# A change to a kernel

A Trainium2 kernel in raw Bass. Each change is traced through the code before it is run; then its result is given, and at the end why.

## The inputs

From the reference program:

~~~python
D_MODEL = 2048
BATCH = 1
SEQ = 128
DEPTH = 1
DEC_BATCH = 1
DEC_SEQ = 512
PAST_LEN = 128
GRID_W = 64
DN_HEADS = 8
DN_DK = 128
DN_DV = 128
DN_CONV = 5
ML_HEADS = 4
ML_DK = 128
ML_DV = 256
CHUNK = 64
N_EXPERTS = 16
EC_CAPACITY = 2
D_EXPERT = 1024
N_MOD = 6
EPS = 1e-6
DN_QK = DN_HEADS * DN_DK
DN_V = DN_HEADS * DN_DV
ML_QK = ML_HEADS * ML_DK
ML_V = ML_HEADS * ML_DV
DN_CONV_CH = 2 * DN_QK + DN_V
IN_SIZES = (DN_QK, DN_QK, DN_V, DN_V, 2 * DN_HEADS, 2 * DN_HEADS,
            ML_QK, ML_QK, ML_V, ML_V, 2 * ML_HEADS, 2 * ML_HEADS,
            D_MODEL, D_MODEL)
D_IN = sum(IN_SIZES)
kernel_name = 'hybrid_deltanet_mlstm_ec_diffusion_step'
_drawn_inputs = setup_inputs
def setup_inputs(seed: int = 0) -> dict:
    key = jax.random.key(seed)
    ks = iter(jax.random.split(key, 40))
    f32 = jnp.float32
    D = D_MODEL
    def nrm(shape, scale):
        return jax.random.normal(next(ks), shape, f32) * scale
    def gain(shape):
        return 1.0 + nrm(shape, 0.02)
    dt = jnp.exp(jax.random.uniform(next(ks), (DEPTH, 2, DN_HEADS), f32, -6.9, -2.3))
    a_init = jax.random.uniform(next(ks), (DEPTH, 2, DN_HEADS), f32, 1.0, 16.0)
    f_bias = jax.random.uniform(next(ks), (DEPTH, 2, ML_HEADS), f32, 3.0, 6.0)
    return {
        'x_prompt': nrm((BATCH, SEQ, D), 1.0),
        'x_sample': nrm((DEC_BATCH, DEC_SEQ, D), 1.0),
        'state_dn': nrm((DEC_BATCH, DEPTH, 2, DN_HEADS, DN_DK, DN_DV), 0.1),
        'state_ml_c': nrm((DEC_BATCH, DEPTH, 2, ML_HEADS, ML_DK, ML_DV), 0.1),
        'state_ml_n': nrm((DEC_BATCH, DEPTH, 2, ML_HEADS, ML_DK), 0.1),
        'state_ml_m': nrm((DEC_BATCH, DEPTH, 2, ML_HEADS), 0.5),
        'c': nrm((DEC_BATCH, D), 1.0),
        'c_ctx': nrm((D,), 1.0),
        'w_mod': nrm((DEPTH, D, N_MOD * D), 0.5 * D ** -0.5),
        'b_mod': nrm((DEPTH, N_MOD * D), 0.02),
        'pre1_gain': gain((DEPTH, D)),
        'w_in': nrm((DEPTH, D, D_IN), D ** -0.5),
        'b_in': nrm((DEPTH, D_IN), 0.02),
        'dn_conv_w': nrm((DEPTH, DN_CONV, DN_CONV_CH), DN_CONV ** -0.5),
        'dn_a_log': jnp.log(a_init),
        'dn_dt_bias': dt + jnp.log(-jnp.expm1(-dt)),
        'dn_onorm': gain((DEPTH, DN_DV)),
        'ml_i_bias': nrm((DEPTH, 2, ML_HEADS), 0.1),
        'ml_f_bias': f_bias,
        'ml_onorm': gain((DEPTH, ML_HEADS, ML_DV)),
        'w_up_a': nrm((DEPTH, DN_V, D), DN_V ** -0.5),
        'w_up_b': nrm((DEPTH, ML_V, D), ML_V ** -0.5),
        'w_out': nrm((DEPTH, D, D), D ** -0.5),
        'post1_gain': gain((DEPTH, D)),
        'pre2_gain': gain((DEPTH, D)),
        'w_router': nrm((DEPTH, D, N_EXPERTS), D ** -0.5),
        'w_gate': nrm((DEPTH, N_EXPERTS, D, D_EXPERT), D ** -0.5),
        'w_up': nrm((DEPTH, N_EXPERTS, D, D_EXPERT), D ** -0.5),
        'w_down': nrm((DEPTH, N_EXPERTS, D_EXPERT, D), D_EXPERT ** -0.5),
        'post2_gain': gain((DEPTH, D)),
    }
def setup_inputs(seed=0):
    import zlib
    import numpy as np
    out = dict(_drawn_inputs(seed))
    spreads = {}
    factors = {'state_ml_c': 2.963,
     'state_ml_n': 4.22,
     'state_ml_m': 2.889,
     'ml_onorm': 4.866,
     'post1_gain': 3.479,
     'post2_gain': 8.0}
    for name, (base, spread) in spreads.items():
        noise = np.random.default_rng([zlib.crc32(name.encode()), seed]).standard_normal(out[name].shape)
        drawn = base * np.exp(spread * noise) if base else spread * noise
        out[name] = jnp.asarray(drawn.astype(out[name].dtype))
    for name, factor in factors.items():
        out[name] = (out[name] * factor).astype(out[name].dtype)
    return out
~~~

## The kernel

This version passes the check below. Parts that the changes do not touch are left out, as marked.

~~~python
from contextlib import ExitStack
import numpy as np
import concourse.bass as bass
from concourse import mybir
ALU = mybir.AluOpType
ACT = mybir.ActivationFunctionType
F32 = mybir.dt.float32
F32R = mybir.dt.float32r
U32 = mybir.dt.uint32
AX = mybir.AxisListType
P = 128
D = 2048
KT = D // P
NP_TOK, NS_TOK = 128, 512
T = NP_TOK + NS_TOK
TT = T // P
GRID_W = 64
ROWS = NS_TOK // GRID_W
H_DN, H_ML, DV_ML = 8, 4, 256
N_EXP, F_EXP = 16, 1024
CAP_P, CAP_S = 2 * NP_TOK // N_EXP, 2 * NS_TOK // N_EXP
CAP = CAP_P + CAP_S
# ... lines 23 to 67 left out
        self.sem = sem
# ... lines 69 to 77 left out
def h4(ap):
    return ap.rearrange("p (h n) -> p h n", h=4)
# ... lines 80 to 86 left out
def phase_modulation(nc, k):
    with ExitStack() as mem:
        def sb(name, shape):
            return mem.enter_context(nc.sbuf_tensor(name, shape, F32))
# ... lines 91 to 102 left out
        landed = [k.sem(f"wmod_landed{b}") for b in range(2)]
        PAIRS = N_MOD_TILES // 8
        def interleaved(eng, mod_pair, x_before=None, x_after=None):
# ... lines 106 to 113 left out
        with nc.Block() as block:
# ... lines 115 to 131 left out
            def _(pe):
# ... lines 133 to 151 left out
                def turn_x(t):
                    pe.wait_ge(s["x_normed"], t + 2)
                    pe.wait_ge(s["hT_written"], t + 1)
                    for kk in range(KT):
                        mm = pe.transpose(k.bank[kk // 4][:, (kk % 4) * P:(kk % 4 + 1) * P],
                                          xn[:, kk * P:(kk + 1) * P], k.ident)
                    mm.then_inc(s["x_turned"], 1)
# ... lines 159 to 214 left out
def phase_first_norm(nc, k):
    shifted, high = k.sem("h_shifted"), k.sem("h_high")
    with nc.Block() as block:
# ... lines 218 to 223 left out
        def _(dve):
            def low(kk):
                dve.wait_ge(high, kk + 1)
                dve.tensor_tensor(k.h_lo[:, kk, :], k.hT[:, kk, :], k.h_hi[:, kk, :].bitcast(F32), ALU.subtract)
# ... lines 228 to 235 left out
def phase_projection(nc, k):
    with ExitStack() as mem:
        def sb(name, shape, dt=F32):
            return mem.enter_context(nc.sbuf_tensor(name, shape, dt))
        w = sb("win_ring", [P, 4, KT, P])
        w_hi, w_lo = ([sb(f"{n}{b}", [P, KT, P], F32R) for b in range(2)] for n in ("win_hi", "win_lo"))
        RAW = T + 8
        CV = T + 4
# ... lines 244 to 254 left out
        landed = [k.sem(f"win_landed{u}") for u in range(4)]
        stored = [k.sem(f"proj_stored{b}") for b in range(2)]
        bank = [[k.bank[2 * b], k.bank[2 * b + 1]] for b in range(2)]
        with nc.Block() as block:
            @block.gpsimd
            def _(pool):
                def load(i, u):
                    pool.wait_ge(s["win_low"], i * 4 + u + 1)
                    pool.dma_start(w[:, u], k.d_win[bass.ds(i * 4 + u, 1)].rearrange("a p k n -> p (a k) n")
                                   ).then_inc(landed[u], 16)
# ... lines 265 to 270 left out
                pe.sem_inc(s["ones"], 1)
# ... lines 272 to 308 left out
            def _(act):
                act.sem_inc(s["evac"], 2)
                act.sem_inc(s["silu"], 1)
                act.sem_inc(s["root"], 1)
                def high(i, base, u):
                    v = base + u
                    act.wait_ge(landed[v % 4], i * 16 + 16 * (v // 4 + 1))
                    act.activation(w_hi[v % 2][:], w[:, v % 4], ACT.Copy).then_inc(s["win_high"], 1)
# ... lines 317 to 324 left out
                def silu(n, out):
                    act.wait_ge(s["conv"], n + 3)
                    act.activation(out[:, 0:NP_TOK], cv[:, 0:NP_TOK], ACT.Silu)
                    act.activation(out[:, NP_TOK:T], cv[:, S_CV:S_CV + NS_TOK], ACT.Silu).then_inc(s["silu"], 1)
# ... lines 329 to 399 left out
            def _(dve):
# ... lines 401 to 403 left out
                def low(i, base, u):
                    v = base + u
                    dve.wait_ge(s["win_high"], i * 4 + (v + 1))
                    dve.tensor_tensor(w_lo[v % 2][:], w[:, v % 4], w_hi[v % 2][:].bitcast(F32), ALU.subtract
                                      ).then_inc(s["win_low"], 1)
                def convolve(i, base, u):
# ... lines 410 to 412 left out
                    for j in range(5):
                        tap = k.chan[:, bass.ds(n * 5 + (V_CONV + j), 1)]
                        src = raw[(base + u) % 2][:, j:j + CV]
# ... lines 416 to 481 left out
def phase_gates(nc, k):
    with ExitStack() as mem:
        def sb(name, shape):
            return mem.enter_context(nc.sbuf_tensor(name, shape, F32))
# ... lines 486 to 549 left out
def phase_deltanet(nc, k):
    with ExitStack() as mem:
        def sb(name, shape):
            return mem.enter_context(nc.sbuf_tensor(name, shape, F32))
# ... lines 554 to 562 left out
        landed = [k.sem(f"dn_landed{d}") for d in range(2)]
# ... lines 564 to 574 left out
        with nc.Block() as block:
            @block.sync
            def _(sp):
                for q, d, h0 in QUADS:
                    sp.dma_start(S[1][q][:], k.d_sdn[d, h0:h0 + 4].rearrange("h p n -> p h n")).then_inc(state_in, 16)
                def load(step, tiles, _):
                    for d in range(2):
                        if not isinstance(step, int):
                            sp.wait_ge(used[d], step * 2)
                        sp.dma_start(staged[d][:], k.d_proj.rearrange("m p t -> p m t")[
                            :, 0:24, bass.ds(tiles[d] * P, P)]).then_inc(landed[d], 16)
# ... lines 586 to 606 left out
            def _(pe):
# ... lines 608 to 620 left out
                def body(step, tiles, x):
# ... lines 622 to 662 left out
            def _(act):
                def body(step, tiles, x):
                    for q, d, h0 in QUADS:
                        A[q].wait_filled(act, step, "kT")
                        act.activation(ktok[q][:], h4(A[q].t[:]), ACT.Copy).then_inc(A[q].emptied, 1)
                        B[q].wait_filled(act, step, "vT")
                        act.activation(vtok[q][:], h4(B[q].t[:]), ACT.Copy).then_inc(B[q].emptied, 1)
                    for q, d, h0 in QUADS:
                        A[q].wait_filled(act, step, "G")
                        for h in range(4):
                            c = d * 8 + h0 + h
                            ex = act.activation(DT[q][:, h, :], A[q].t[:, h * P:(h + 1) * P], ACT.Exp,
                                                bias=col(k.nG[:], tiles[d], c, c + 1))
                        ex.then_inc(A[q].emptied, 1)
                    for s in LEVELS[1:]:
                        for q, d, h0 in QUADS:
                            A[q].wait_filled(act, step, f"XT{s}")
                            act.activation(XT[q][:], h4(A[q].t[:]), ACT.Copy).then_inc(A[q].emptied, 1)
                    for q, d, h0 in QUADS:
                        A[q].wait_filled(act, step, "P")
                        for h in range(4):
                            c = d * 8 + h0 + h
                            act.activation(vn[q][:, h, :], A[q].t[:, h * P:(h + 1) * P], ACT.Copy,
                                           scale=col(k.beta[:], tiles[d], c, c + 1))
                            ex = act.activation(vs[q][:, h, :], A[q].t[:, h * P:(h + 1) * P], ACT.Copy,
                                                scale=col(k.bw[:], tiles[d], c, c + 1))
                        ex.then_inc(A[q].emptied, 1)
                steps(act, body)
            @block.vector
            def _(dve):
                dve.wait_ge(zeroed, 1)
                dve.wait_ge(state_in, 64)
                def body(step, tiles, x):
                    for q, d, h0 in QUADS:
# ... lines 697 to 706 left out
                        dve.tensor_tensor(sc[q][:], h4(B[q].t[:]), DT[q][:], ALU.mult).then_inc(B[q].emptied, 1)
# ... lines 708 to 715 left out
                    for n, s in enumerate(LEVELS[1:], 1):
# ... lines 717 to 720 left out
                        for q, d, h0 in QUADS:
                            B[q].wait_filled(dve, step, f"XY{s}")
                            xs = sources(X[q][:].rearrange("p h n -> p (h n)"), s, d)
                            dve.tensor_tensor(xs, xs, B[q].t[:, 0:2 * P].rearrange("p (b s) -> p b s", s=s),
                                              ALU.subtract).then_inc(B[q].emptied, 1)
# ... lines 726 to 760 left out
                    if x == 0:
                        dve.sem_inc(prompt_done, 4)
# ... lines 763 to 765 left out
def phase_mlstm(nc, k):
    DA = DV_ML + 1
    with ExitStack() as mem:
        def sb(name, shape):
            return mem.enter_context(nc.sbuf_tensor(name, shape, F32))
# ... lines 771 to 781 left out
        bank = [{f: Bank(k.bank[4 * d + n], k.sem(f"ml{f}_filled{d}"), k.sem(f"ml{f}_emptied{d}"), M_FILLS[f])
                 for n, f in enumerate("ABCD")} for d in range(2)]
        landed = [k.sem(f"ml_landed{d}") for d in range(2)]
        sems = ("ready", "dgC", "dgM", "max", "expo", "scalars", "kw", "nu", "den")
        s = [{n: k.sem(f"ml_{n}{d}") for n in sems} for d in range(2)]
        state_in, state_out, prompt_done = k.sem("ml_state_in"), k.sem("ml_state_out"), k.sem("ml_prompt_done")
# ... lines 788 to 795 left out
        with nc.Block() as block:
            @block.sync
            def _(sp):
# ... lines 799 to 803 left out
                def load(step, tiles, _):
                    for d in range(2):
                        if not isinstance(step, int):
                            bank[d]["A"].wait_filled(sp, step + -1, "NP3")
                        sp.dma_start(staged[d][:], k.d_proj.rearrange("m p t -> p m t")[
                            :, T_MLQ:T_MLQ + 16, bass.ds(tiles[d] * P, P)]).then_inc(landed[d], 16)
# ... lines 810 to 819 left out
            def _(pool):
# ... lines 821 to 826 left out
                def body(step, tiles, _):
                    for d in range(2):
                        if not isinstance(step, int):
                            bank[d]["D"].wait_filled(pool, step + -1, "Cbc")
                        pool.tensor_tensor(dg[d][:], all_heads(k.ident), per_head(gate(k.ci, tiles, d), P), ALU.mult
                                           ).then_inc(s[d]["dgC"], 1)
                steps(pool, body)
            @block.tensor
            def _(pe):
                pe.wait_ge(s[0]["ready"], 1)
                def body(step, tiles, x):
                    for d in range(2):
                        b = bank[d]
                        pe.wait_ge(landed[d], step * 16 + 16)
# ... lines 841 to 850 left out
                        b["D"].wait_free(pe, step, "Cbc")
# ... lines 852 to 855 left out
                        mm.then_inc(b["D"].filled, 1)
# ... lines 857 to 863 left out
                    for d in range(2):
                        b = bank[d]
                        pe.wait_ge(s[d]["dgM"], step + 1)
                        b["D"].wait_free(pe, step, "Mbc")
# ... lines 868 to 871 left out
                        mm.then_inc(b["D"].filled, 1)
# ... lines 873 to 897 left out
            def _(act):
                act.wait_ge(s[0]["ready"], 1)
                def body(step, tiles, x):
                    for d in range(2):
                        b = bank[d]
                        b["A"].wait_filled(act, step, "kT")
                        if not isinstance(step, int):
                            act.wait_ge(s[d]["kw"], step)
                        act.activation(ktok[d][:], h4(b["A"].t[:]), ACT.Copy).then_inc(b["A"].emptied, 1)
                        for n, f in enumerate("BC"):
                            b[f].wait_filled(act, step, ("v01", "v23")[n])
                            act.activation(vtok[d][:, 2 * n:2 * n + 2, 0:DV_ML],
                                           b[f].t[:].rearrange("p (h n) -> p h n", h=2), ACT.Copy
                                           ).then_inc(b[f].emptied, 1)
                    for d in range(2):
                        b = bank[d]
                        b["D"].wait_filled(act, step, "Mbc")
                        if not isinstance(step, int):
                            act.wait_ge(s[d]["scalars"], step)
                        act.activation(nMl[d][:].unsqueeze(2), h4(b["D"].t[:])[:, :, END[d]:END[d] + 1], ACT.Copy)
                        for h in range(4):
                            act.activation(ET[d][:, h, :], b["D"].t[:, h * P:(h + 1) * P], ACT.Exp,
                                           bias=gate(k.ci, tiles, d, h))
                        act.drain().then_inc(b["D"].emptied, 1)
                    for d in range(2):
                        act.wait_ge(s[d]["expo"], step + 1)
                        for t4 in (inter, enm, carry, wS):
                            act.activation(t4[d][:], t4[d][:], ACT.Exp)
                        act.drain().then_inc(s[d]["scalars"], 1)
                    for h in range(4):
                        for d in range(2):
                            fq = "BC"[h % 2]
                            bank[d][fq].wait_filled(act, step, f"NQ{h}")
                            act.activation(nu[d][:, h, :], bank[d][fq].t[:, 0:DA], ACT.Copy,
                                           scale=inter[d][:, h:h + 1]).then_inc(bank[d][fq].emptied, 1)
                steps(act, body)
            @block.vector
            def _(dve):
# ... lines 936 to 939 left out
                def body(step, tiles, x):
                    for d in range(2):
                        b = bank[d]
                        b["D"].wait_filled(dve, step, "Cbc")
                        dve.tensor_reduce(mx[d][:], h4(b["D"].t[:]), AX.X, ALU.max).then_inc(b["D"].emptied, 1)
# ... lines 945 to 954 left out
                    for d in range(2):
                        b = bank[d]
                        b["D"].wait_emptied(dve, step, "Mbc")
# ... lines 958 to 1003 left out
                    if x == 0:
                        dve.sem_inc(prompt_done, 1)
                steps(dve, body)
def phase_branch_outputs(nc, k):
    with ExitStack() as mem:
        def sb(name, shape):
            return mem.enter_context(nc.sbuf_tensor(name, shape, F32))
# ... lines 1011 to 1014 left out
        gate_in = [k.sem("z_in"), k.sem("mo_in")]
        gated, meaned, rooted, scaled, turned, read = (k.sem(n) for n in ("bo_gated", "bo_meaned", "bo_rooted",
# ... lines 1017 to 1019 left out
        with nc.Block() as block:
# ... lines 1021 to 1025 left out
            def _(act):
# ... lines 1027 to 1029 left out
                for b, f in enumerate((ACT.Silu, ACT.Sigmoid)):
                    act.wait_ge(gate_in[b], 16)
                    act.activation(gate[b][:], gate[b][:], f).then_inc(gated, 1)
            @block.vector
            def _(dve):
# ... lines 1035 to 1049 left out
                dve.wait_ge(gated, 2)
                n = 0
                for b in range(2):
                    y = (k.yaT, k.ybT)[b]
                    for t in range(TT):
                        for half in range(2):
                            bank = k.bank[n % 8]
                            dve.wait_ge(turned, n + 1)
                            for j in range(4):
                                c = 4 * half + j
                                gain = k.chan[:, V_DNG:V_DNG + 1] if b == 0 else k.chan[:, V_MLG + c:V_MLG + c + 1]
                                src = bank[:, j * P:(j + 1) * P]
                                if b == 1 and t > 0:
                                    w0, wn = (t - 1) * (P // ROWS), P // ROWS
                                    src = src.rearrange("p (c r) -> p c r", r=ROWS)
# ... lines 1065 to 1088 left out
def phase_merge(nc, k):
    with ExitStack() as mem:
        def sb(name, shape, dt=F32):
            return mem.enter_context(nc.sbuf_tensor(name, shape, dt))
# ... lines 1093 to 1095 left out
        w_hi, w_lo = ([sb(f"{n}{b}", [P, KT, P], F32R) for b in range(2)] for n in ("merge_w_hi", "merge_w_lo"))
        gt = [sb(f"merge_gates{b}", [P, 2, T]) for b in range(2)]
        gated = [sb(f"merge_gated_{j}", [P, T]) for j in "ab"]
        s = {n: k.sem(n) for n in ("w_high", "w_low", "y_high", "y_low", "merge_summed", "merge_sig", "merge_read",
                                   "merged", "out_read")}
        landed = [k.sem(f"merge_landed{u}") for u in range(2)]
        gates_in = [k.sem(f"merge_gates_in{u}") for u in range(2)]
# ... lines 1103 to 1109 left out
        with nc.Block() as block:
            @block.sync
            def _(sp):
                for src, base in ((k.d_wup, 0), (k.d_wout, KT)):
                    with sp.Fori(0, KT // 2) as i:
                        for u in range(2):
                            sp.wait_ge(s["w_low"], i * 2 + (base + u + 1))
                            sp.dma_start(w[:, u], src[bass.ds(i * 2 + u, 1)].rearrange("a p k n -> p (a k) n")
                                         ).then_inc(landed[u], 16)
# ... lines 1119 to 1159 left out
            def _(act):
                act.sem_inc(s["out_read"], 2)
                def high(i, base, u):
                    if isinstance(i, int):
                        act.wait_ge(landed[u], 16 * ((base + u) // 2 + 1))
                    else:
                        act.wait_ge(landed[u], i * 16 + 16 * (base // 2 + 1))
                    act.activation(w_hi[u][:], w[:, u], ACT.Copy).then_inc(s["w_high"], 1)
                def split_y(first):
                    for kk in range(KT):
                        if first:
                            act.wait_ge(s["merged"], kk + 1)
                        act.activation(y_hi[:, kk, :], y[:, kk, :], ACT.Copy).then_inc(s["y_high"], 1)
# ... lines 1173 to 1199 left out
            def _(dve):
                dve.sem_inc(s["w_low"], 2)
                dve.sem_inc(s["merge_read"], 2)
                def low(i, base, u):
                    dve.wait_ge(s["w_high"], i * 2 + (base + u + 1))
                    dve.tensor_tensor(w_lo[u][:], w[:, u], w_hi[u][:].bitcast(F32), ALU.subtract
                                      ).then_inc(s["w_low"], 1)
                def split_y(first):
                    for kk in range(KT):
                        dve.wait_ge(s["y_high"], first + kk + 1)
                        dve.tensor_tensor(y_lo[:, kk, :], y[:, kk, :], y_hi[:, kk, :].bitcast(F32), ALU.subtract
                                          ).then_inc(s["y_low"], 1)
                def merge_tile(i, base, u):
# ... lines 1213 to 1221 left out
                    dve.tensor_tensor(y[:].rearrange("p m t -> p (m t)")[:, bass.ds(n * T, T)], gated[0][:],
                                      gated[1][:], ALU.add).then_inc(s["merged"], 1)
# ... lines 1224 to 1238 left out
def phase_residual_router(nc, k):
    with ExitStack() as mem:
        def sb(name, shape):
            return mem.enter_context(nc.sbuf_tensor(name, shape, F32))
# ... lines 1243 to 1249 left out
        s = {n: k.sem(n) for n in ("rr_w", "rr_sq_even", "rr_sq_odd", "rr_xT_turned", "rr_xT", "rr_sum", "rr_root", "rr_rr", "rr_x1", "rr_h2", "rr_turned",
                                   "rr_copied", "rr_logits", "rr_sub", "rr_exp", "rr_aff", "rr_affT")}
        stored = [k.sem(f"rr_stored{b}") for b in range(2)]
        x_in = [k.sem(f"rr_x_in{b}") for b in range(2)]
        src = (k.y2T, k.xT)
        order = [(what, t) for what in range(2) for t in range(TT)]
        with nc.Block() as block:
# ... lines 1257 to 1320 left out
            def _(act):
                for r in range(2):
                    for kk in range(0, KT, 2):
# ... lines 1324 to 1327 left out
                        act.activation(sq[kk % 4][:], src[r][:, kk, :], ACT.Square).then_inc(s["rr_sq_even"], 1)
# ... lines 1329 to 1390 left out
def phase_choice(nc, k):
    with ExitStack() as mem:
# ... lines 1393 to 1396 left out
        chosen, turned, zeroed, y_zeroed = (k.sem(n) for n in ("chosen", "choice_turned", "zero_made", "y_zeroed"))
        g2_out = k.sem("g2_out")
        with nc.Block() as block:
# ... lines 1400 to 1415 left out
            def _(dve):
                for lo, hi, s0, cap in ((0, NP_TOK, 0, CAP_P), (NP_TOK, T, CAP_P, CAP_S)):
                    v = k.affT[:, lo:hi]
# ... lines 1419 to 1424 left out
                        dve.match_replace(v, val[:, a:b], v, MASKED_ROW)
                        dve.drain()
                dve.tensor_copy(indf[:], ind[:])
                dve.drain()
                dve.tensor_scalar(indf[:, CAP_P:CAP], indf[:, CAP_P:CAP], float(NP_TOK), None, ALU.add)
                dve.drain().then_inc(chosen, 1)
                dve.wait_ge(turned, 1)
                dve.tensor_copy(k.gateT[:], k.bank[0][0:CAP, 0:N_EXP])
                dve.tensor_copy(k.idx[:], k.bank[0][0:CAP, N_EXP:2 * N_EXP])
            @block.tensor
            def _(pe):
                pe.wait_ge(chosen, 1)
                pe.transpose(k.bank[0][0:CAP, 0:N_EXP], val[:], k.ident[0:N_EXP, 0:N_EXP])
# ... lines 1438 to 1473 stand in the diff
                    pool.indirect_dma_start(xe[b][:], None, k.d_h2[:, :],
                                            bass.IndirectOffsetOnAxis(ap=k.idx[:, e_col:e_col + 1], axis=0)
                                            ).then_inc(s[f"xe_landed{b}"], 16)
                pool.sem_inc(s["rows_free"], 2)
# ... lines 1478 to 1563 stand in the diff
        def sb(name, shape):
            return mem.enter_context(nc.sbuf_tensor(name, shape, F32))
        row = [sb(f"g2_row{c}", [P, D]) for c in range(2)]
        y = [sb(f"y_in{b}", [P, D]) for b in range(2)]
        x1 = [sb(f"x1_in{b}", [P, D]) for b in range(2)]
        sq = sb("y_sq", [P, D])
        ms = [sb(f"y_ms{b}", [P, 1]) for b in range(2)]
        rs = [sb(f"y_rs{b}", [P, 1]) for b in range(2)]
        rows_in, summed, rooted, done = (k.sem(n) for n in ("g2_rows_in", "y_summed", "y_rooted", "y_done"))
        landed = [k.sem(f"y_landed{b}") for b in range(2)]
        stored = [k.sem(f"out_stored{b}") for b in range(2)]
        with nc.Block() as block:
            @block.sync
            def _(sp):
                for t in range(TT):
# ... lines 1579 to 1582 left out
                    sp.dma_start(y[b][:], k.d_y[t * P:(t + 1) * P, :]).then_inc(landed[b], 16)
                    sp.dma_start(x1[b][:], k.d_x1[t * P:(t + 1) * P, :]).then_inc(landed[b], 16)
                    if t < 2:
                        sp.dma_start(row[t][:], k.d_g2[t:t + 1, :].to_broadcast([P, D])).then_inc(rows_in, 16)
# ... lines 1587 to 1595 left out
            def _(act):
                for t in range(TT):
                    b = t % 2
                    act.wait_ge(landed[b], 32 * (t // 2 + 1))
# ... lines 1600 to 1605 left out
                    act.activation(rs[b][:], ms[b][:], ACT.Sqrt, bias=k.eps, scale=1.0 / D).then_inc(rooted, 1)
# ... lines 1607 to 1618 left out
def build(nc, ins, outs):
    with ExitStack() as ctx:
# ... lines 1621 to 1628 left out
        def sb(stack, name, shape, dt=F32):
            return stack.enter_context(nc.sbuf_tensor(name, shape, dt))
# ... lines 1631 to 1633 left out
        k.bank = [ctx.enter_context(nc.psum_tensor(f"bank{b}", [P, 512], F32)) for b in range(8)]
# ... lines 1635 to 1640 left out
        k.gateT = sb(ctx, "gateT", [CAP, N_EXP])
        k.idx = sb(ctx, "idx", [CAP, N_EXP], U32)
        k.ident = k.const[:, C_ID:C_ID + P]
        k.tri = [k.const[:, C_TRI + d * P:C_TRI + (d + 1) * P] for d in range(2)]
        k.neg = [k.const[:, C_NEG + d * P:C_NEG + (d + 1) * P] for d in range(2)]
        k.ones = k.const[:, C_ONES:C_ONES + P]
# ... lines 1647 to 1650 left out
        with ExitStack() as front:
# ... lines 1652 to 1654 left out
                    k.hT = sb(inner, "hT", [P, KT, T])
# ... lines 1656 to 1668 left out
            k.y2T = back.enter_context(nc.sbuf_tensor("y_parts", [P, KT, T], F32, side="right"))
# ... lines 1670 to 1673 left out
            k.xT = sb(back, "xT", [P, KT, T])
# ... lines 1675 to 1678 left out
def constants():
    c = np.zeros((P, N_CONST), np.float32)
    j, i = np.meshgrid(np.arange(P), np.arange(P), indexing="ij")
    c[:, C_ID:C_ID + P] = j == i
    for d, ok in enumerate((j <= i, j >= i)):
        c[:, C_TRI + d * P:C_TRI + (d + 1) * P] = ok
        c[:, C_NEG + d * P:C_NEG + (d + 1) * P] = np.where(ok, 0.0, NEG)
    c[:, C_ONES:C_ONES + P] = 1.0
    for n, s in enumerate(LEVELS):
        same = j // (2 * s) == i // (2 * s)
        low, high = (j // s) % 2, (i // s) % 2
        for d in range(2):
            mask = same & (low == d) & (high == 1 - d)
            if s == 1:
                c[:, C_LEV + d * P:C_LEV + (d + 1) * P] = mask
            a = C_CMP + (2 * n + d) * (P // 2)
            c[:, a:a + P // 2] = mask.T[:, (np.arange(P) // s) % 2 == d]
    return c
# ... lines 1697 to 1702 stand in the diff
    f = np.float32
    w_in, b_in = x["w_in"][0], x["b_in"][0]
    cuts = np.cumsum([0, 1024, 1024, 1024, 1024, 16, 16, 512, 512, 1024, 1024, 8, 8, 2048, 2048])
    names = ("dq", "dk", "dv", "dz", "db", "da", "mq", "mk", "mv", "mo", "mi", "mf", "ga", "gb")
    part = {n: slice(cuts[i], cuts[i + 1]) for i, n in enumerate(names)}
    order = ("dq", "dk", "dv", "mq", "mk", "mv", "dz", "mo", "ga", "gb")
    gates = ("db", "da", "mi", "mf")
    w_gates = np.concatenate([w_in[:, part[n]] for n in gates] + [np.zeros((D, P - 48), f)], 1)
    w_tiles = np.concatenate([tiles_of(w_in[:, part[n]]) for n in order] + [tiles_of(w_gates)])
    chan = np.zeros((P, N_CHAN), f)
    cond = np.stack([x["c_ctx"], x["c"][0]], 1)
    chan[:, V_COND:V_BMOD] = cond.reshape(KT, P, 2).transpose(1, 0, 2).reshape(P, 2 * KT)
    chan[:, V_BMOD:V_PRE1] = channels(x["b_mod"][0])
    for at, n in ((V_PRE1, "pre1_gain"), (V_POST1, "post1_gain"), (V_PRE2, "pre2_gain"), (V_POST2, "post2_gain")):
        chan[:, at:at + KT] = channels(x[n][0])
    chan[:, V_BIN:V_CONV - 1] = np.concatenate([channels(b_in[part[n]]) for n in order], 1)
    chan[0:48, V_CONV - 1] = np.concatenate([b_in[part[n]] for n in gates])
    chan[:, V_CONV:V_L2S] = x["dn_conv_w"][0].reshape(5, 24, P).transpose(2, 1, 0).reshape(P, 120)
    chan[:, V_L2S:V_L2S + 8], chan[:, V_L2S + 8:V_L2S + 16] = float(P), 1.0
    chan[:, V_L2B:V_L2B + 8], chan[:, V_L2B + 8:V_L2B + 16] = P * EPS, EPS
    chan[:, V_DNG] = x["dn_onorm"][0]
    chan[:, V_MLG:V_MLG + 8] = channels(x["ml_onorm"][0].reshape(-1))
    row = np.concatenate([x["dn_dt_bias"].reshape(-1), x["ml_f_bias"].reshape(-1), x["ml_i_bias"].reshape(-1),
                          x["dn_a_log"].reshape(-1), x["state_ml_m"].reshape(-1)])
    return {
        "d_const": constants(), "d_chan": chan, "d_rowp": np.ascontiguousarray(np.broadcast_to(row, (P, N_ROWP))),
        "d_x": np.concatenate([x["x_prompt"][0], x["x_sample"][0]]),
        "d_wmod": tiles_of(x["w_mod"][0]), "d_win": w_tiles,
        "d_sdn": x["state_dn"][0, 0], "d_smc": x["state_ml_c"][0, 0], "d_smn": x["state_ml_n"][0, 0],
# ... lines 1732 to 1739 stand in the diff
         ("o_smn", (2, H_ML, P)), ("o_smm", (2, H_ML))]
def kernel(**inputs):
    import concourse.bacc as bacc
    from concourse.bass_utils import run_bass_kernel_spmd
    arrays = lay_out({n: np.asarray(a) for n, a in inputs.items()})
    nc = bacc.Bacc("TRN2", target_bir_lowering=False, num_devices=1)
    ins = {n: nc.dram_tensor(n, a.shape, F32, kind="ExternalInput").ap() for n, a in arrays.items()}
    outs = {n: nc.dram_tensor(n, shape, F32, kind="ExternalOutput").ap() for n, shape in _OUTS}
    build(nc, ins, outs)
    r = run_bass_kernel_spmd(nc, [arrays], core_ids=[0]).results[0]
    return (r["o_yp"][None], r["o_ys"][None], r["o_sdn"][None, None], r["o_smc"][None, None],
            r["o_smn"][None, None], r["o_smm"][None, None])
~~~

## The check

Each version is built for the chip and then run in the instruction-level simulator with its race detector on. The run must end, and the outputs must be finite and agree with the reference within bounds. A version can fail by a data race, a semaphore race, a deadlock, NaN or inf, wrong values, a read of memory that it has not written, or a refusal by the build. The simulator fills memory that was never written with NaN and refuses most reads of bytes that still belong to an earlier tile.

## Change 1, to the kernel above

~~~diff
--- before.py
+++ after.py
@@ -1438,36 +1438,50 @@
                 pe.transpose(k.bank[0][0:CAP, N_EXP:2 * N_EXP], indf[:], k.ident[0:N_EXP, 0:N_EXP]
                              ).then_inc(turned, 1)
 def phase_experts(nc, k):
-    NW = 24
-    NSLOT = 12
+    NW, NSLOT, NSPLIT = 24, 8, 4
+    NGU = 16
     FT = F_EXP // P
     DC = 256
+    HALF = 512
     with ExitStack() as mem:
-        def sb(name, shape):
-            return mem.enter_context(nc.sbuf_tensor(name, shape, F32))
-        w = sb("expert_ring", [P, NSLOT, KT, P])
+        def sb(name, shape, dt=F32):
+            return mem.enter_context(nc.sbuf_tensor(name, shape, dt))
+        w = sb("expert_ring", [P, NSLOT, D])
+        w_hi, w_lo = ([sb(f"{n}{r}", [P, 4, HALF], F32R) for r in range(NSPLIT)] for n in ("expert_hi", "expert_lo"))
         xe = [sb(f"xe{b}", [CAP, D]) for b in range(2)]
-        xT = sb("xeT", [P, KT, CAP])
-        sg = sb("silu_gate", [P, 2, CAP])
+        x_hi, x_lo = (sb(n, [P, KT, P], F32R) for n in ("xeT_hi", "xeT_lo"))
+        sg = sb("silu_gate", [CAP, HALF])
+        hr = sb("hidden_rows", [CAP, HALF])
         hT = sb("hiddenT", [P, FT, CAP])
         ye = [sb(f"ye{b}", [CAP, D]) for b in range(2)]
-        s = {n: k.sem(n) for n in ("xe_landed0", "xe_landed1", "xe_turned", "xeT_copied", "w_used", "silu_done",
-                                   "hidden", "ye_done", "scattered", "rows_free")}
+        s = {n: k.sem(n) for n in ("xe_landed0", "xe_landed1", "xe_turned", "x_high", "x_low", "x_padded",
+                                   "we_high", "we_low", "we_used", "down_used", "silu_done", "hidden", "h_turned",
+                                   "h_copied", "ye_done", "scattered", "rows_free")}
         landed = [k.sem(f"we_landed{j}") for j in range(NSLOT)]
+        gate_bank, up_bank = k.bank[0:2], k.bank[2:4]
+        x_bank, h_bank, down_bank = k.bank[4:6], k.bank[4], k.bank[6:8]
+        def experts(eng, body):
+            with eng.Fori(0, N_EXP // 2 - 1) as i:
+                for b in range(2):
+                    body(i, b, True)
+            for b in range(2):
+                body(N_EXP // 2 - 1, b, b == 0)
         with nc.Block() as block:
             @block.sync
             def _(sp):
                 with sp.Fori(0, N_EXP) as e:
                     for j in range(NW):
-                        sp.wait_ge(s["w_used"], e * NW + (j + 1))
-                        if j < 16:
-                            src = (k.d_wgate, k.d_wup_e)[j % 2][bass.ds(e * FT + j // 2, 1)]
-                            sp.dma_start(w[:, j % NSLOT], src.rearrange("a p k n -> p (a k) n")
-                                         ).then_inc(landed[j % NSLOT], 16)
+                        if j < NSLOT:
+                            sp.wait_ge(s["down_used"], e * 8 + (j + 1))
                         else:
-                            src = k.d_wdown[bass.ds(e * 8 + (j - 16), 1)]
-                            sp.dma_start(w[:, j % NSLOT].rearrange("p k n -> p (k n)"),
-                                         src.rearrange("a p k n -> p (a k n)")).then_inc(landed[j % NSLOT], 16)
+                            sp.wait_ge(s["we_low"], e * NGU + (j - NSLOT + 1))
+                        if j < NGU:
+                            half, which, part = j // 8, j // 4 % 2, j % 4
+                            src = (k.d_wgate, k.d_wup_e)[which][bass.ds(e * 8 + (4 * half + part), 1)]
+                        else:
+                            src = k.d_wdown[bass.ds(e * 8 + (j - NGU), 1)]
+                        sp.dma_start(w[:, j % NSLOT], src.rearrange("a p k n -> p (a k n)")
+                                     ).then_inc(landed[j % NSLOT], 16)
             @block.gpsimd
             def _(pool):
                 def gather(e_col, b):
@@ -1478,86 +1492,160 @@
                 for e in range(2):
                     gather(e, e)
                 for e in range(N_EXP):
+                    if e + 2 < N_EXP:
+                        pool.wait_ge(s["xe_turned"], 4 * e + 4)
+                        gather(e + 2, e % 2)
                     pool.wait_ge(s["ye_done"], 4 * e + 4 + 2)
                     if e > 0:
                         pool.wait_ge(s["scattered"], 16 * e)
                         pool.sem_inc(s["rows_free"], 1)
                     pool.indirect_dma_start(k.d_y[:, :], bass.IndirectOffsetOnAxis(ap=k.idx[:, e:e + 1], axis=0),
                                             ye[e % 2][:], None, compute_op=ALU.add).then_inc(s["scattered"], 16)
-                    if e + 2 < N_EXP:
-                        pool.wait_ge(s["xe_turned"], 4 * e + 4)
-                        gather(e + 2, e % 2)
                 pool.wait_ge(s["scattered"], 16 * N_EXP)
-            def experts(eng, body):
-                with eng.Fori(0, N_EXP // 2) as i:
-                    for b in range(2):
-                        body(i, b)
+            def wait_landed(eng, i, b, j):
+                eng.wait_ge(landed[j % NSLOT], i * 96 + (48 * b + 16 * (j // NSLOT + 1)))
             @block.tensor
             def _(pe):
-                pe.sem_inc(s["w_used"], NSLOT)
-                def body(i, b):
-                    def arrived(j):
-                        pe.wait_ge(landed[j % NSLOT], i * 64 + (32 * b + 16 * (j // NSLOT) + 16))
-                    pe.wait_ge(s[f"xe_landed{b}"], i * 16 + 16)
+                pe.sem_inc(s["down_used"], NSLOT)
+                def turn_x(i, b):
+                    pe.wait_ge(s[f"xe_landed{b % 2}"], i * 16 + (16 * (b // 2) + 16))
                     for r in range(4):
-                        pe.wait_ge(s["xeT_copied"], i * 8 + (4 * b + r + 1))
+                        if r >= 2:
+                            pe.wait_ge(s["x_low"], i * 8 + (4 * b + r - 1))
                         for j in range(4):
                             kk = 4 * r + j
-                            mm = pe.transpose(k.bank[r % 2][:, j * P:j * P + CAP], xe[b][:, kk * P:(kk + 1) * P],
-                                              k.ident[0:CAP, 0:CAP])
+                            mm = pe.transpose(x_bank[r % 2][:, j * P:j * P + CAP],
+                                              xe[b % 2][:, kk * P:(kk + 1) * P], k.ident[0:CAP, 0:CAP])
                         mm.then_inc(s["xe_turned"], 1)
-                    pe.wait_ge(s["xeT_copied"], i * 8 + (4 * b + 4 + 2))
-                    for f in range(FT):
-                        pe.wait_ge(s["hidden"], i * 16 + (8 * b + f + 1))
-                        for g in range(2):
-                            j = 2 * f + g
-                            arrived(j)
-                            for kk in range(KT):
-                                mm = pe.matmul(k.bank[2 + 2 * (f % 2) + g][:, 0:CAP], w[:, j % NSLOT, kk, :],
-                                               xT[:, kk, :], start=(kk == 0), stop=(kk == KT - 1))
-                            mm.then_inc(s["w_used"], 1)
-                    pe.wait_ge(s["hidden"], i * 16 + (8 * b + 8 + 2))
+                def turn_hidden(i, b, c):
+                    pe.wait_ge(s["hidden"], i * 4 + (2 * b + c + 3))
+                    pe.wait_ge(s["h_copied"], i * 4 + (2 * b + c + 1))
+                    for f in range(4):
+                        mm = pe.transpose(h_bank[:, f * P:f * P + CAP], hr[:, f * P:(f + 1) * P],
+                                          k.ident[0:CAP, 0:CAP])
+                    mm.then_inc(s["h_turned"], 1)
+                def body(i, b, more):
+                    pe.wait_ge(s["x_low"], i * 8 + (4 * b + 4))
+                    for j in range(NGU):
+                        c, which, part = j // 8, j // 4 % 2, j % 4
+                        out = (gate_bank, up_bank)[which][c]
+                        if j % 8 == 0:
+                            pe.wait_ge(s["hidden"], i * 4 + (2 * b + c + 1))
+                        pe.wait_ge(s["we_low"], i * (2 * NGU) + (NGU * b + j + 1))
+                        for q in range(4):
+                            kk = 4 * part + q
+                            hi, lo = w_hi[j % NSPLIT][:, q, :], w_lo[j % NSPLIT][:, q, :]
+                            pe.matmul(out[:], x_hi[:, kk, :], hi, start=(kk == 0), stop=False)
+                            pe.matmul(out[:], x_hi[:, kk, :], lo, start=False, stop=False)
+                            mm = pe.matmul(out[:], x_lo[:, kk, :], hi, start=False, stop=(kk == KT - 1))
+                        mm.then_inc(s["we_used"], 1)
+                        if j == 9:
+                            turn_hidden(i, b, 0)
+                    turn_hidden(i, b, 1)
                     for c in range(8):
-                        j = 16 + c
-                        arrived(j)
-                        wd = w[:, j % NSLOT].rearrange("p k n -> p (k n)").rearrange("p (k n) -> p k n", n=DC)
+                        if c == 4 and more:
+                            turn_x(i, b + 1)
+                        j = NGU + c
+                        wait_landed(pe, i, b, j)
+                        wd = w[:, j % NSLOT].rearrange("p (k n) -> p k n", n=DC)
                         if c % 2 == 0:
                             pe.wait_ge(s["ye_done"], i * 8 + (4 * b + c // 2 + 1))
                         for kk in range(FT):
-                            mm = pe.matmul(k.bank[6 + c // 2 % 2][0:CAP, (c % 2) * DC:(c % 2 + 1) * DC],
+                            if c == 0 and kk % 4 == 0:
+                                pe.wait_ge(s["h_copied"], i * 4 + (2 * b + kk // 4 + 2))
+                            mm = pe.matmul(down_bank[c // 2 % 2][0:CAP, (c % 2) * DC:(c % 2 + 1) * DC],
                                            hT[:, kk, :], wd[:, kk, :], start=(kk == 0), stop=(kk == FT - 1))
-                        mm.then_inc(s["w_used"], 1)
+                        mm.then_inc(s["down_used"], 1)
+                pe.wait_ge(s["x_padded"], 1)
+                turn_x(0, 0)
                 experts(pe, body)
             @block.scalar
             def _(act):
-                act.sem_inc(s["xeT_copied"], 2)
-                def body(i, b):
+                act.sem_inc(s["h_copied"], 1)
+                def high(i, b, j):
+                    wait_landed(act, i, b, j)
+                    if not (isinstance(i, int) and i == 0 and b == 0 and j < NSPLIT):
+                        act.wait_ge(s["we_used"], i * (2 * NGU) + (NGU * b + j + 1 - NSPLIT))
+                    act.activation(w_hi[j % NSPLIT][:], w[:, j % NSLOT].rearrange("p (k n) -> p k n", n=HALF), ACT.Copy
+                                   ).then_inc(s["we_high"], 1)
+                def x_high(i, b):
                     for r in range(4):
                         act.wait_ge(s["xe_turned"], i * 8 + (4 * b + r + 1))
-                        act.activation(xT[:, 4 * r:4 * r + 4, :], h4(k.bank[r % 2][:])[:, :, 0:CAP], ACT.Copy
-                                       ).then_inc(s["xeT_copied"], 1)
-                    for f in range(FT):
-                        act.wait_ge(s["w_used"], i * 48 + (24 * b + NSLOT + 2 * f + 1))
-                        act.wait_ge(s["hidden"], i * 16 + (8 * b + f + 1))
-                        act.activation(sg[:, f % 2, :], k.bank[2 + 2 * (f % 2)][:, 0:CAP], ACT.Silu
-                                       ).then_inc(s["silu_done"], 1)
+                        act.activation(x_hi[:, 4 * r:4 * r + 4, 0:CAP], h4(x_bank[r % 2][:])[:, :, 0:CAP], ACT.Copy
+                                       ).then_inc(s["x_high"], 1)
+                def silu(i, b, c):
+                    act.wait_ge(s["we_used"], i * (2 * NGU) + (NGU * b + 8 * c + 4))
+                    act.wait_ge(s["hidden"], i * 4 + (2 * b + c + 2))
+                    act.activation(sg[:], gate_bank[c][0:CAP, :], ACT.Silu).then_inc(s["silu_done"], 1)
+                def copy_hidden(i, b, c):
+                    act.wait_ge(s["h_turned"], i * 4 + (2 * b + c + 2))
+                    act.activation(hT[:, 4 * c:4 * c + 4, :], h4(h_bank[:])[:, :, 0:CAP], ACT.Copy
+                                   ).then_inc(s["h_copied"], 1)
+                def body(i, b, more):
+                    for j in range(NGU):
+                        if j in (3, 11):
+                            silu(i, b, j // 8)
+                        if j == 15:
+                            copy_hidden(i, b, 1)
+                        if j + NSPLIT < NGU:
+                            high(i, b, j + NSPLIT)
+                        elif more:
+                            high(i, b + 1, j + NSPLIT - NGU)
+                        if j == 9:
+                            copy_hidden(i, b, 0)
+                    if more:
+                        x_high(i, b + 1)
+                for j in range(NSPLIT):
+                    high(0, 0, j)
+                act.wait_ge(s["x_padded"], 1)
+                x_high(0, 0)
                 experts(act, body)
             @block.vector
             def _(dve):
                 dve.sem_inc(s["hidden"], 2)
+                dve.sem_inc(s["h_turned"], 1)
                 dve.sem_inc(s["ye_done"], 2)
-                def body(i, b):
-                    for f in range(FT):
-                        dve.wait_ge(s["silu_done"], i * 16 + (8 * b + f + 1))
-                        dve.wait_ge(s["w_used"], i * 48 + (24 * b + NSLOT + 2 * f + 2))
-                        dve.tensor_tensor(hT[:, f, :], k.bank[3 + 2 * (f % 2)][:, 0:CAP], sg[:, f % 2, :], ALU.mult
-                                          ).then_inc(s["hidden"], 1)
+                ones = k.ones[:, CAP:P].unsqueeze(1).to_broadcast([P, KT, P - CAP])
+                for x in (x_hi, x_lo):
+                    dve.tensor_tensor(x[:, :, CAP:P], ones, ones, ALU.subtract)
+                dve.drain().then_inc(s["x_padded"], 1)
+                def low(i, b, j):
+                    dve.wait_ge(s["we_high"], i * (2 * NGU) + (NGU * b + j + 1))
+                    dve.tensor_tensor(w_lo[j % NSPLIT][:], w[:, j % NSLOT].rearrange("p (k n) -> p k n", n=HALF),
+                                      w_hi[j % NSPLIT][:].bitcast(F32), ALU.subtract).then_inc(s["we_low"], 1)
+                def x_low(i, b):
+                    for r in range(4):
+                        dve.wait_ge(s["x_high"], i * 8 + (4 * b + r + 1))
+                        dve.tensor_tensor(x_lo[:, 4 * r:4 * r + 4, 0:CAP], h4(x_bank[r % 2][:])[:, :, 0:CAP],
+                                          x_hi[:, 4 * r:4 * r + 4, 0:CAP].bitcast(F32), ALU.subtract
+                                          ).then_inc(s["x_low"], 1)
+                def hidden(i, b, c):
+                    dve.wait_ge(s["silu_done"], i * 4 + (2 * b + c + 1))
+                    dve.wait_ge(s["we_used"], i * (2 * NGU) + (NGU * b + 8 * c + 8))
+                    dve.wait_ge(s["h_turned"], i * 4 + (2 * b + c + 1))
+                    dve.tensor_tensor(hr[:], up_bank[c][0:CAP, :], sg[:], ALU.mult).then_inc(s["hidden"], 1)
+                def gated(i, b, c):
+                    dve.wait_ge(s["down_used"], i * 16 + (8 * b + 2 * c + 2 + NSLOT))
+                    dve.tensor_scalar(ye[b][:, c * 512:(c + 1) * 512], down_bank[c % 2][0:CAP, :],
+                                      k.gateT[:, bass.ds(i * 2 + b, 1)], None, ALU.mult).then_inc(s["ye_done"], 1)
+                def body(i, b, more):
+                    for j in range(NGU):
+                        if j in (7, 15):
+                            hidden(i, b, j // 8)
+                        if j + NSPLIT < NGU:
+                            low(i, b, j + NSPLIT)
+                        elif more:
+                            low(i, b + 1, j + NSPLIT - NGU)
                     dve.wait_ge(s["rows_free"], i * 2 + (b + 1))
-                    for c in range(4):
-                        dve.wait_ge(s["w_used"], i * 48 + (24 * b + NSLOT + 16 + 2 * c + 2))
-                        dve.tensor_scalar(ye[b][:, c * 512:(c + 1) * 512], k.bank[6 + c % 2][0:CAP, :],
-                                          k.gateT[:, bass.ds(i * 2 + b, 1)], None, ALU.mult
-                                          ).then_inc(s["ye_done"], 1)
+                    gated(i, b, 0)
+                    gated(i, b, 1)
+                    if more:
+                        x_low(i, b + 1)
+                    gated(i, b, 2)
+                    gated(i, b, 3)
+                for j in range(NSPLIT):
+                    low(0, 0, j)
+                x_low(0, 0)
                 experts(dve, body)
 def phase_final(nc, k):
     with ExitStack() as mem:
@@ -1697,6 +1785,10 @@
 def tiles_of(w, width=P):
     kk, n = w.shape
     return np.ascontiguousarray(w.reshape(kk // P, P, n // width, width).transpose(2, 1, 0, 3))
+def halves_of(w):
+    e, kk, n = w.shape
+    w = w.reshape(e, kk // (4 * P), 4, P, n // 512, 512)
+    return np.ascontiguousarray(w.transpose(0, 4, 1, 3, 2, 5)).reshape(-1, P, 4, 512)
 def channels(v):
     return v.reshape(-1, P).T
 def lay_out(x):
@@ -1732,8 +1824,7 @@
         "d_wup": np.concatenate([tiles_of(x["w_up_a"][0]), tiles_of(x["w_up_b"][0])], 2),
         "d_wout": tiles_of(x["w_out"][0]),
         "d_wrouter": np.ascontiguousarray(x["w_router"][0].reshape(KT, P, N_EXP).transpose(1, 0, 2)),
-        "d_wgate": np.concatenate([tiles_of(w) for w in x["w_gate"][0]]),
-        "d_wup_e": np.concatenate([tiles_of(w) for w in x["w_up"][0]]),
+        "d_wgate": halves_of(x["w_gate"][0]), "d_wup_e": halves_of(x["w_up"][0]),
         "d_wdown": np.concatenate([tiles_of(w, 256) for w in x["w_down"][0]]),
     }
 _OUTS = [("o_yp", (NP_TOK, D)), ("o_ys", (NS_TOK, D)), ("o_sdn", (2, H_DN, P, P)), ("o_smc", (2, H_ML, P, DV_ML)),
~~~

### Trace

1. Hunks in order.
- `phase_experts` constants: `NSLOT` 12 to 8, `NSPLIT = 4`, `NGU = 16`, `HALF = 512`.
- Buffers: ring `[P, 8, D]`, four `w_hi` and four `w_lo` in F32R, `x_hi`/`x_lo` padded to 128 columns, `sg`, `hr`, `hT`; a new semaphore set; banks 0-1 gate, 2-3 up, 4-5 x, 4 hidden, 6-7 down.
- SP: loads gated by `down_used` (j < 8) or `we_low` (j >= 8).
- Pool: the gather for expert e+2 moves ahead of the scatter of e.
- PE: x is stationary, three matmuls per k tile, `turn_hidden`, and `turn_x` for the next expert inside the down loop.
- ACT: `high`, `silu`, `copy_hidden`, `x_high`, with the splits running four tiles ahead.
- DVE: padding, `low`, `hidden`, `gated`, `x_low`, same lead.
- Host: `halves_of` lays out gate and up weights.

2. Space. Ring 8 x 8192 = 64 KiB, splits 8 x 8192 = 64 KiB, `xe` 16, `x_hi` and `x_lo` 16, `ye` 16, `sg` and `hr` 4, `hT` 2.5: about 182.5 KiB. The Trainium skill's SBUF page gives about 208 KiB usable. The constants have 128+256+256+128 columns plus the level masks, under 8 KiB, and the other resident tensors are partly in left-out lines. The total cannot be formed exactly, but nothing printed carries it near the limit.

3. Host layout. `halves_of` for one expert reshapes to (4, 4, P, 2, 512) and transposes to (half, part, P, q, n), so the row is `e*8 + 4*half + part`. SP reads `e * 8 + (4 * half + part)`. PE uses `kk = 4 * part + q`. These agree.

4. Operands and padding. Each gate or up matmul writes 512 fp32 columns, one 2 KiB bank, and has 128 stationary columns. Columns 80..127 of `x_hi` and `x_lo` are written by DVE as ones minus ones before `x_padded`; ACT and PE wait for it. The other columns come from `x_high` and `x_low`, and PE waits `x_low >= 4` before its first matmul. Nothing unwritten is read here.

5. Ring reuse. Is a slot overwritten while still needed? Load 8 into slot 0 waits `we_low >= 1`; that `low` follows `we_high`, so both readers of load 0 are done. Load 16 waits `we_low >= 9`. Load 0 of expert 1 waits `down_used >= 1*8 + 1 = 9`. `pe.sem_inc(s["down_used"], NSLOT)` supplies 8, so 9 needs down chunk 0 of expert 0, the reader of load 16 in slot 0. The reuse is safe.

6. First trip of ACT. The prologue does `high` 0..3 and `x_high(0, 0)`. In body j = 0..3 come `high` 4..7, whose `we_used` thresholds are 1..4; at j = 3 `silu(0)` waits `we_used >= 4` and `hidden >= 2`, met by PE tile 3 and the initial 2. At j = 9, `high` 13 waits `we_used >= 10`, then `copy_hidden(0)` waits `h_turned >= 2`. PE turns hidden half 0 after tile 9, after `hidden >= 3`, which DVE gives at its j = 7. That passes, and `h_copied` becomes 1 + 1 = 2. At j = 11 `silu(1)` waits `we_used >= 12`: PE tile 11 needs `we_low >= 12`, given at DVE j = 7 after `hidden(0)`. `high` 15 follows. All of this moves forward.

7. Does ACT get past j = 12? There `j + NSPLIT = 16` is not below `NGU`, and `more` is True, so `high(i, b + 1, j + NSPLIT - NGU)` is `high(0, 1, 0)`. Its first line is `wait_landed(act, 0, 1, 0)`: `landed[0] >= 0*96 + (48*1 + 16*1) = 64`. Slot 0 gets loads 0, 8 and 16 of expert 0, 48 in all. The fourth increment of 16 is load 0 of expert 1, which by step 5 needs `down_used >= 9`.

8. What does down chunk 0 of expert 0 need? PE reaches it after `turn_hidden(i, b, 1)`, which waits `hidden >= 0 + (0 + 1 + 3) = 4`. Within the chunk at kk = 4 it waits `h_copied >= 0 + (0 + 1 + 2) = 3`; only after kk = 7 does `mm.then_inc(s["down_used"], 1)` fire. `h_copied` stands at 2, and the third comes from `copy_hidden(i, b, 1)`, which ACT issues at j == 15. ACT is held at j = 12, three trips earlier on the same in-order queue. So ACT waits for the load, the load for PE's down chunk, and the chunk for ACT.

9. Does DVE escape, or close a second ring? `hidden` starts at 2, reaches 3 at j = 7, and gets 4 only at j = 15. At j = 12 DVE runs `low(0, 1, 0)`, which waits `we_high >= 0 + (16 + 0 + 1) = 17`. ACT has given 16, tiles 0..15. DVE is held too, so PE stops even in `turn_hidden(0, 0, 1)` at `hidden >= 4`. Two cycles exist at the same point.

10. Could another increment free it? `down_used` is incremented by PE alone: the initial 8 and one per chunk. `landed[0]` is incremented only by SP's loads. `h_copied` has ACT's initial 1 and its copies. Gate and up tiles feed `we_used`, not `down_used`. Timing changes none of these counts; the Fori's first trip has `i = 0`, b = 0, more = True unconditionally.

11. Other places, briefly. `xe` reuse: the gather of e+2 waits `xe_turned >= 4*e + 4`, all four groups of transposes of e, and it precedes the scatter harmlessly. Bank 4 is shared by `x_bank[0]` and `h_bank`, but `turn_x` of the next expert is at c == 4, after both `h_copied` waits. `x_bank` r >= 2 waits `x_low`, which follows both readers. `gate_bank` and `up_bank` refills wait on `hidden`. In `h_turned`, DVE's initial 1 precedes any PE increment through `hidden >= 3`. No race appears before the stop.

12. Weighing: build-time rules and space show nothing against the kernel, and up to tile 15 of expert 0 the accesses are ordered. The cycle of steps 7 to 9 is met in expert 0 on every schedule, before any output is complete. The forecast is that the run stops with ACT, DVE, PE and SP waiting on each other.

Verdict before the run: it deadlocks (chance of passing: 2 in 100).

### Result

The version deadlocked.

~~~text
DeadlockException: Deadlock detected!
simulate(): machine quiescent with 6 timeline(s) still parked — deadlock:
  Core 0: SP waits for PE, PE waits for DVE, DVE waits for ACT, ACT waits for SP.
  The program has branches, so an instruction said to be still to come may never run.
  Core 0: SP is stuck at I-11915 (FusedRegOps, just before kernel.py:1483): down_used (Sem156) is 8 and must be >= 9. PE I-9737 (Matmult, kernel.py:1556) would add 1, but comes 15 instructions after I-9715, where PE is stuck; 31 more instructions would add to it.
  Core 0: PE is stuck at I-9715 (EventSemaphore, just before kernel.py:1524): hidden (Sem158) is 3 and must be >= 4. DVE I-11269 (TensorTensor, kernel.py:1626) adds 1 on each pass of its loop, and DVE is stuck in that loop at I-11293; 7 more instructions would add to it.
  Core 0: DVE is stuck at I-11293 (TensorTensor, kernel.py:1614): we_high (Sem153) is 16 and must be >= 17. ACT I-10861 (Activation, kernel.py:1569) adds 1 on each pass of its loop, and ACT is stuck in that loop at I-10937; 59 more instructions would add to it.
  Core 0: ACT is stuck at I-10937 (RegisterAlu, just before kernel.py:1569): we_landed0 (Sem164) is 48 and must be >= 64. SP I-9136 (DMACopy, kernel.py:1483) adds 16 on each pass of its loop, and SP is stuck in that loop at I-11915; 2 more instructions would add to it.
  ... the rest is left out
~~~

## Trying a fix

Steps 7 to 9 found it: ACT at `we_landed0` 48 of 64, DVE at `we_high` 16 of 17, PE at `hidden` 3 of 4, SP at `down_used` 8 of 9. The second `hidden` and `copy_hidden` must precede the next expert's splits, at j = 12, not 15.

~~~diff
--- before.py
+++ after.py
@@ -1586,5 +1586,5 @@
                         if j in (3, 11):
                             silu(i, b, j // 8)
-                        if j == 15:
+                        if j == 12:
                             copy_hidden(i, b, 1)
                         if j + NSPLIT < NGU:
@@ -1631,5 +1631,5 @@
                 def body(i, b, more):
                     for j in range(NGU):
-                        if j in (7, 15):
+                        if j in (7, 12):
                             hidden(i, b, j // 8)
                         if j + NSPLIT < NGU:
~~~

At j = 12 DVE has issued `low` 15, so `we_used` reaches 16 and `hidden` 4; PE then turns the half and ACT raises `h_copied` to 3. Down chunks 0 to 3 free loads 0 to 3 for the four leading splits, after which `gated` and `x_low` release `turn_x`. No count or buffer changes. The remaining risk is a later race or wrong value that the early stop hid; the recounted waits show none. Chance of passing: 88 in 100.

The patched version passed the check.

The patched version passed, so the deadlock is gone and no race or wrong value showed behind it in the simulator; it was not run on a chip. The patch cures the fault and adds no wait. The next expert's leading splits still do not overlap tiles 12 to 15: their loads wait on the down chunks. An overlap there would need those loads to go into slots that no down chunk has to free. Neither edit was run alone.

## Why change 1 failed

An in-order engine must not wait for a ring fill whose slot is freed only by work that needs a later instruction of that same engine. The rule comes from the queue order of ACT and DVE and from SP's `down_used` wait. Before the change only PE read the ring, in load order; no wait of ACT or DVE needed a load of a later expert, and no split ran ahead.

A chip would hang too (not run): the code's waits are unsatisfiable, a cause of hangs the Trainium skill's page "Debugging Trainium Hangs" names.

The trace in hindsight. The forecast was right. Steps 7 to 9 decided it and hold. PE's printed stop is the `hidden` wait of step 9; the `h_copied` wait of step 8 lies beyond it, so the patched version had to move both `hidden` and `copy_hidden`. Step 2 rested on left-out lines for the resident tensors and the level masks; since the run got as far as this deadlock, the build accepted the space and the operands. Step 11 covered some accesses that the deadlock kept from running; the pass of the patched version agrees with it. The words "before any output is complete" in step 12 rest on left-out lines: the state outputs of the earlier phases may be stored by then.

To carry over. When a change makes in-order engines wait for a ring fill ahead of work that they still have to do, compute which fill each early wait needs, and check that the loader can issue it without work those same engines do later.
